# A change to a kernel

A Trainium2 kernel in Tile for eight cores. Each change is traced through the code before it is run; then its result is given, and at the end why.

## The reference

~~~python
import jax, jax.numpy as jnp
from jax import lax
import numpy as np
D_MODEL = 1024
BATCH = 1
SEQ = 1024
DEPTH = 1
N_META = 16
ROPE_THETA = 10000.0
EPS = 1e-6
BLOCK_Q = 128
MLA_HEADS = 8
MLA_Q_RANK = 256
MLA_KV_RANK = 128
MLA_NOPE_DIM = 64
MLA_ROPE_DIM = 32
MLA_QK_DIM = MLA_NOPE_DIM + MLA_ROPE_DIM
MLA_V_DIM = 64
DSA_HEADS = 8
DSA_HEAD_DIM = 64
IDX_HEADS = 8
IDX_DIM = 64
TOPK_MAX = 256
MIX_WIDTH = MLA_HEADS * MLA_V_DIM + DSA_HEADS * DSA_HEAD_DIM
IN_SIZES = (MLA_Q_RANK, MLA_KV_RANK, MLA_ROPE_DIM,
            DSA_HEADS * DSA_HEAD_DIM, DSA_HEADS * DSA_HEAD_DIM, DSA_HEADS * DSA_HEAD_DIM,
            IDX_HEADS * IDX_DIM, IDX_DIM, IDX_HEADS)
C_IN = sum(IN_SIZES)
D_FF_RAW = -(-8 * D_MODEL // 3)
D_FF = -(-D_FF_RAW // 256) * 256
kernel_name = 'hybrid_mla_dsa_meta_layer'
def rmsnorm(x, g):
    x32 = x.astype(jnp.float32)
    y = x32 * lax.rsqrt(jnp.mean(x32 * x32, axis=-1, keepdims=True) + EPS)
    return (y * g.astype(jnp.float32)).astype(x.dtype)
def rope(x, pos):
    half = x.shape[-1] // 2
    inv = jnp.power(ROPE_THETA, -jnp.arange(half, dtype=jnp.float32) / half)
    ang = pos.astype(jnp.float32)[:, None] * inv[None, :]
    cos = jnp.cos(ang)[:, None, :]
    sin = jnp.sin(ang)[:, None, :]
    x32 = x.astype(jnp.float32)
    x1, x2 = x32[..., :half], x32[..., half:]
    return jnp.concatenate([x1 * cos - x2 * sin, x2 * cos + x1 * sin], axis=-1).astype(x.dtype)
def to_blocks(a):
    b, tp = a.shape[0], a.shape[1]
    return a.reshape((b, tp // BLOCK_Q, BLOCK_Q) + a.shape[2:]).swapaxes(0, 1)
def from_blocks(a):
    a = a.swapaxes(0, 1)
    return a.reshape((a.shape[0], a.shape[1] * a.shape[2]) + a.shape[3:])
def causal_block_attention(q, k, v):
    tp = q.shape[1]
    scale = q.shape[-1] ** -0.5
    kpos = jnp.arange(tp)
    def one_block(args):
        qb, blk = args
        qpos = blk * BLOCK_Q + jnp.arange(BLOCK_Q)
        s = jnp.einsum('bqhd,bkhd->bhqk', qb, k, preferred_element_type=jnp.float32) * scale
        s = jnp.where((kpos[None, :] <= qpos[:, None])[None, None], s, -jnp.inf)
        p = jax.nn.softmax(s, axis=-1).astype(v.dtype)
        return jnp.einsum('bhqk,bkhd->bqhd', p, v)
    out = lax.map(one_block, (to_blocks(q), jnp.arange(tp // BLOCK_Q)))
    return from_blocks(out)
def indexed_sparse_attention(q, k, v, q_idx, k_idx, w_idx, topk):
    tp = q.shape[1]
    scale = q.shape[-1] ** -0.5
    idx_scale = IDX_DIM ** -0.5
    kpos = jnp.arange(tp)
    def one_block(args):
        qb, qib, wib, blk = args
        qpos = blk * BLOCK_Q + jnp.arange(BLOCK_Q)
        causal = kpos[None, :] <= qpos[:, None]
        logits = jnp.einsum('bqhd,bkd->bqhk', qib, k_idx, preferred_element_type=jnp.float32) * idx_scale
        score = jnp.einsum('bqh,bqhk->bqk', wib.astype(jnp.float32), jax.nn.relu(logits))
        score = jnp.where(causal[None], score, -jnp.inf)
        _, sel = lax.top_k(score, topk)
        valid = sel <= qpos[None, :, None]
        k_sel = jax.vmap(lambda kb, ib: kb[ib])(k, sel)
        v_sel = jax.vmap(lambda vb, ib: vb[ib])(v, sel)
        s = jnp.einsum('bqhd,bqkhd->bhqk', qb, k_sel, preferred_element_type=jnp.float32) * scale
        s = jnp.where(valid[:, None], s, -jnp.inf)
        p = jax.nn.softmax(s, axis=-1).astype(v.dtype)
        return jnp.einsum('bhqk,bqkhd->bqhd', p, v_sel)
    out = lax.map(one_block, (to_blocks(q), to_blocks(q_idx), to_blocks(w_idx), jnp.arange(tp // BLOCK_Q)))
    return from_blocks(out)
def hybrid_mixer(u, pos, topk, w_in, q_norm_g, w_uq, kv_norm_g, w_ukv, w_o):
    b, tp, _ = u.shape
    proj = u @ w_in
    splits = [int(v) for v in np.cumsum(IN_SIZES)[:-1]]
    c_q, c_kv, k_r, q_s, k_s, v_s, q_i, k_i, w_i = jnp.split(proj, splits, axis=-1)
    q = (rmsnorm(c_q, q_norm_g) @ w_uq).reshape(b, tp, MLA_HEADS, MLA_QK_DIM)
    q_mla = jnp.concatenate([q[..., :MLA_NOPE_DIM], rope(q[..., MLA_NOPE_DIM:], pos)], axis=-1)
    kv = (rmsnorm(c_kv, kv_norm_g) @ w_ukv).reshape(b, tp, MLA_HEADS, MLA_NOPE_DIM + MLA_V_DIM)
    k_rope = rope(k_r[:, :, None, :], pos)
    k_mla = jnp.concatenate([kv[..., :MLA_NOPE_DIM],
                             jnp.broadcast_to(k_rope, (b, tp, MLA_HEADS, MLA_ROPE_DIM))], axis=-1)
    v_mla = kv[..., MLA_NOPE_DIM:]
    o_mla = causal_block_attention(q_mla, k_mla, v_mla)
    q_s = rope(q_s.reshape(b, tp, DSA_HEADS, DSA_HEAD_DIM), pos)
    k_s = rope(k_s.reshape(b, tp, DSA_HEADS, DSA_HEAD_DIM), pos)
    v_s = v_s.reshape(b, tp, DSA_HEADS, DSA_HEAD_DIM)
    q_i = rope(q_i.reshape(b, tp, IDX_HEADS, IDX_DIM), pos)
    k_i = rope(k_i[:, :, None, :], pos)[:, :, 0, :]
    w_i = w_i * (IDX_HEADS ** -0.5)
    o_dsa = indexed_sparse_attention(q_s, k_s, v_s, q_i, k_i, w_i, topk)
    o = jnp.concatenate([o_mla.reshape(b, tp, MLA_HEADS * MLA_V_DIM),
                         o_dsa.reshape(b, tp, DSA_HEADS * DSA_HEAD_DIM)], axis=-1)
    return o @ w_o
def swiglu(u, w_gate, w_up, w_down):
    return (jax.nn.silu(u @ w_gate) * (u @ w_up)) @ w_down
def setup_float32(seed: int = 0) -> dict:
    key = jax.random.key(0)
    ks = jax.random.split(key, 16)
    f32 = jnp.float32
    def w(k, shape, fan_in):
        return jax.random.normal(k, shape, f32) * (fan_in ** -0.5)
    def g(k, shape):
        return 1.0 + 0.02 * jax.random.normal(k, shape, f32)
    return {
        'x': jax.random.normal(ks[0], (BATCH, SEQ, D_MODEL), f32),
        'meta_tokens': jax.random.normal(ks[1], (N_META, D_MODEL), f32),
        'attn_norm_g': g(ks[2], (DEPTH, D_MODEL)),
        'w_in': w(ks[3], (DEPTH, D_MODEL, C_IN), D_MODEL),
        'mla_q_norm_g': g(ks[4], (DEPTH, MLA_Q_RANK)),
        'w_uq': w(ks[5], (DEPTH, MLA_Q_RANK, MLA_HEADS * MLA_QK_DIM), MLA_Q_RANK),
        'mla_kv_norm_g': g(ks[6], (DEPTH, MLA_KV_RANK)),
        'w_ukv': w(ks[7], (DEPTH, MLA_KV_RANK, MLA_HEADS * (MLA_NOPE_DIM + MLA_V_DIM)), MLA_KV_RANK),
        'w_o': w(ks[8], (DEPTH, MIX_WIDTH, D_MODEL), MIX_WIDTH),
        'ffn_norm_g': g(ks[9], (DEPTH, D_MODEL)),
        'w_gate': w(ks[10], (DEPTH, D_MODEL, D_FF), D_MODEL),
        'w_up': w(ks[11], (DEPTH, D_MODEL, D_FF), D_MODEL),
        'w_down': w(ks[12], (DEPTH, D_FF, D_MODEL), D_FF),
        'final_norm_g': g(ks[13], (D_MODEL,)),
    }
def reference_float32(x, meta_tokens, attn_norm_g, w_in, mla_q_norm_g, w_uq, mla_kv_norm_g, w_ukv, w_o,
              ffn_norm_g, w_gate, w_up, w_down, final_norm_g):
    b, seq, _ = x.shape
    topk = min(TOPK_MAX, seq // 4)
    meta = jnp.broadcast_to(meta_tokens[None].astype(x.dtype), (b, N_META, D_MODEL))
    h = jnp.concatenate([meta, x], axis=1)
    t = h.shape[1]
    tp = -(-t // BLOCK_Q) * BLOCK_Q
    h = jnp.pad(h, ((0, 0), (0, tp - t), (0, 0)))
    pos = jnp.arange(tp, dtype=jnp.int32)
    for l in range(DEPTH):
        h = h + hybrid_mixer(rmsnorm(h, attn_norm_g[l]), pos, topk, w_in[l], mla_q_norm_g[l], w_uq[l],
                             mla_kv_norm_g[l], w_ukv[l], w_o[l])
        h = h + swiglu(rmsnorm(h, ffn_norm_g[l]), w_gate[l], w_up[l], w_down[l])
    h = rmsnorm(h, final_norm_g)
    return h[:, N_META:t]
_drawn_inputs = setup_float32
def setup_float32(seed=0):
    import zlib
    import numpy as np
    out = dict(_drawn_inputs(seed))
    spreads = {}
    factors = {'attn_norm_g': 5.028,
     'mla_q_norm_g': 8.0,
     'mla_kv_norm_g': 8.0,
     'ffn_norm_g': 3.887,
     'final_norm_g': 2.744}
    for name, (base, spread) in spreads.items():
        noise = np.random.default_rng([zlib.crc32(name.encode()), seed]).standard_normal(out[name].shape)
        drawn = base * np.exp(spread * noise) if base else spread * noise
        out[name] = __import__('jax').numpy.asarray(drawn.astype(out[name].dtype))
    for name, factor in factors.items():
        out[name] = (out[name] * factor).astype(out[name].dtype)
    return out
def setup_inputs():
    return {k: jnp.asarray(v).astype(jnp.bfloat16) for k, v in setup_float32(0).items()}
def reference(**inputs):
    out = reference_float32(**{k: v.astype(jnp.float32) for k, v in inputs.items()})
    return jax.tree.map(lambda v: v.astype(jnp.bfloat16), out)
~~~

## The kernel

This version passes the check below. Parts that the changes do not touch are left out, as marked.

~~~python
import ml_dtypes
import numpy as np
import concourse.bass as bass
from concourse import mybir
from concourse.libnrt import PhysicalAddress, get_dma_mask_from_physical, logical_to_physical_core_id
F32 = mybir.dt.float32
BF16 = mybir.dt.bfloat16
F16 = mybir.dt.float16
I32 = mybir.dt.int32
ALU = mybir.AluOpType
AF = mybir.ActivationFunctionType
AX = mybir.AxisListType
# ... lines 13 to 19 stand in the diff
    def cs(pos, half):
        inv = np.power(np.float32(10000.0), -np.arange(half, dtype=np.float32) / np.float32(half)).astype(np.float32)
        ang = (pos.astype(np.float32)[:, None] * inv[None, :]).astype(np.float32).astype(np.float64)
        return np.cos(ang), np.sin(ang)
    def rows(pos):
# ... lines 25 to 41 stand in the diff
    return main, meta
def kernel(tc, ins, outs):
    nc = tc.nc
    V, S, G, T, SY = nc.vector, nc.scalar, nc.gpsimd, nc.tensor, nc.sync
    x = ins["x"]
    w_in = ins["w_in"][0].rearrange("(k p) c -> p k c", p=128)
    tabs = _tables()
    t_main = nc.inline_tensor(tabs[0], name="tmain")
    t_meta = nc.inline_tensor(tabs[1], name="tmeta")
    t_eyeb = nc.inline_tensor(np.eye(128).astype(ml_dtypes.bfloat16), name="teyeb")
    t_eyeh = nc.inline_tensor(np.eye(128).astype(np.float16), name="teyeh")
    pid = SY.partition_id()
# ... lines 54 to 64 left out
    ):
        def f4(shape, dt=F32):
            return pf4.tile(shape, dt, name="f4", tag="f4")
        def f2(shape, dt=F32):
            return pf2.tile(shape, dt, name="f2", tag="f2")
        def b2(shape, dt=F16):
            return pb2.tile(shape, dt, name="b2", tag="b2")
        def W(shape):
            return pw.tile(shape, BF16, name="W", tag="W")
        def big(dt=F32, n=1024):
            return psb.tile([128, n], dt, name="big", tag="big")
        def sm(dt=F32, n=512):
            return pss.tile([128, n], dt, name="sm", tag="sm")
        def ac(dt=F32, n=512):
            return pss.tile([128, n], dt, name="ac", tag="ac")
        SYNC = mybir.DependencyInfo(mybir.DependencyClass.Sync, mybir.DependencyReason.DATA)
        def gate(dma, after):
# ... lines 82 to 88 stand in the diff
        g8 = cst.tile([8, 128], BF16, name="g8")
        w_ki = wt.tile([128, 8, 72], BF16, name="w_ki")
        w_qi = W([128, 8, 512])
        gkv = cst.tile([128, 128], BF16, name="gkv")
        gq = cst.tile([128, 256], BF16, name="gq")
        w_kvr = wt.tile([128, 8, 160], BF16, name="w_kvr")
        w_cqq = W([128, 3584])
        w_cq = w_cqq[:, 0:2048].rearrange("p (k c) -> p k c", k=8)
        w_uq = w_cqq[:, 2048:3584].rearrange("p (k c) -> p k c", k=2)
        w_ukv = wt.tile([128, 1024], BF16, name="w_ukv")
        SY.dma_start(out=xb[:], in_=x.rearrange("o (i c) d -> (o c) i d", c=8)[bass.ds(pid, 1), :, :].rearrange("o i d -> (o i) d"))
        SY.dma_start(out=w_ki[:], in_=w_in[:, :, 2464:2536])
        S.dma_start(out=eyeb[:], in_=t_eyeb[:, :])
        S.dma_start(out=g8[:], in_=ins["attn_norm_g"][0].rearrange("(k p) -> k p", p=128))
        S.dma_start(out=xmb[:], in_=ins["meta_tokens"][:, :])
# ... lines 104 to 106 left out
        S.activation(out=warm[:], in_=mhalf[:], func=AF.Square)
        SY.dma_start(out=tm[:], in_=t_main[bass.ds(pid, 1), :, :].rearrange("o i d -> (o i) d"))
        S.dma_start(out=eyeh[:], in_=t_eyeh[:, :])
        S.dma_start(out=tmm[:], in_=t_meta[:, :])
        for q in range(2):
            SY.dma_start(out=w_qi[:, :, 256 * q:256 * q + 256], in_=w_in[:, :, 1952 + 256 * q:2208 + 256 * q])
        SY.dma_start(out=w_kvr[:], in_=w_in[:, :, 256:416])
        S.dma_start(out=gkv[:], in_=ins["mla_kv_norm_g"][0:1, :].to_broadcast([128, 128]))
        S.dma_start(out=gq[:], in_=ins["mla_q_norm_g"][0:1, :].to_broadcast([128, 256]))
        SY.dma_start(out=w_cq, in_=w_in[:, :, 0:256])
        w_ks, w_vs, w_qs = W([128, 8, 512]), W([128, 8, 512]), W([128, 8, 512])
        gf = cst.tile([128, 1024], BF16, name="gf")
        gfin = cst.tile([128, 1024], BF16, name="gfin")
        junk = wk.tile([128, 1040], BF16, name="junk")
        junk2 = wk.tile([128, 1040], BF16, name="junk2")
# ... lines 122 to 124 left out
        st = cst.tile([128, 64], F32, name="st")
        stm = cst.tile([16, 16], F32, name="stm")
# ... lines 127 to 132 left out
        KIV = pw.tile([128, 2, 8, 256], F16, name="KIV", tag="W")
        KI, KV = KIV[:, 0], KIV[:, 1]
        KR = cst.tile([128, 8, 128], F16, name="KR")
        KS = pw.tile([128, 8, 512], F16, name="KS", tag="W")
        VS = W([128, 8, 512])
        w_o = [W([128, 4, 1024]) for _ in range(2)]
        kiM = cst.tile([128, 2, 16], F16, name="kiM")
        kvM = cst.tile([128, 256], F16, name="kvM")
        krM = cst.tile([128, 128], F16, name="krM")
        ksM = cst.tile([128, 4, 16], F16, name="ksM")
        vsM = cst.tile([128, 512], BF16, name="vsM")
        kiL = wk.tile([128, 256], F16, name="kiL")
        kvL = wk.tile([128, 256], F16, name="kvL")
        krL = wk.tile([128, 128], F16, name="krL")
        ksL = wk.tile([128, 512], F16, name="ksL")
        vsL = wk.tile([128, 512], BF16, name="vsL")
        qiT = wk.tile([128, 8, 128], F16, name="qiT", tag="qi2")
        cqT = wk.tile([128, 2, 128], F16, name="cqT")
        qT = wk.tile([128, 4, 8, 32], F16, name="qT")
        qaT = wk.tile([128, 4, 8, 32], F16, name="qaT")
        qsT = wk.tile([128, 4, 4, 2, 32], F16, name="qsT")
        wukT = wk.tile([64, 8, 128], BF16, name="wukT", tag="wk2")
        score = wk.tile([128, 1040], F32, name="score")
        mask = cst.tile([128, 1024], BF16, name="mask")
        sel = cst.tile([128, 4, 4, 32], BF16, name="sel")
        groups = [list(range(8))]
# ... lines 159 to 165 stand in the diff
            trig = cc.last_trigger
            cc.wait_inc(cc.sems[slot], 16, acquire=[dst])
            return trig
        SHUF = "R (b j) f -> S (R j) b f"
        G.memset(onesf[:], 1.0)
        dio = f4([128, 8, 8, 16], I32)
        G.iota(dio[:], pattern=[[128, 8], [1, 8], [8, 16]], base=0, channel_multiplier=-8)
        G.tensor_copy(sel[:], eyeb[:].rearrange("p (g q) -> p g q", g=4).unsqueeze(2).to_broadcast([128, 4, 4, 32]))
        pg = ac(BF16, 1024)
# ... lines 175 to 181 left out
        S.activation(out=junk[:, 0:1024], in_=xb[:], func=AF.Square, accum_out=st[:, 0:1])
# ... lines 183 to 190 left out
        def scaled_pe(r, n):
            V.tensor_scalar(out=diag[0:n, 0:n], in0=eyeh[0:n, 0:n], scalar1=r, scalar2=None, op0=ALU.mult)
            pr = ac()
            T.matmul(pr[:, 0:n], lhsT=onesf[0:n, :], rhs=diag[0:n, 0:n], start=True, stop=True)
            return pr
        def scaled(pr, src, n, lo):
            V.tensor_tensor(out=uf[:, :, lo:lo + n], in0=src, in1=pr[:, 0:n].unsqueeze(1).to_broadcast([128, 8, n]), op=ALU.mult)
        def proj(ps, w, lo, hi, both=False, meta=False, ks=range(8)):
            m = slice(128, 144) if meta else slice(0, 128)
            us = [uh, ul] if both else [uf]
            for k in ks:
                for j, u in enumerate(us):
                    T.matmul(ps, lhsT=u[:, k, m], rhs=w[:, k, lo:hi], start=(k == 0 and j == 0), stop=(k == 7 and j == len(us) - 1))
        def rope(out, src, nh, d, r, np_=128, tab=None, off=0, eng=None, add=None):
            tab = tm if tab is None else tab
            eng = eng or V
            h = d // 2
            o = off
            cos = tab[0:np_, o:o + d].unsqueeze(1).to_broadcast([np_, nh, d])
            ns = tab[0:np_, o + d:o + d + h].unsqueeze(1).to_broadcast([np_, nh, h])
            ps_ = tab[0:np_, o + d + h:o + 2 * d].unsqueeze(1).to_broadcast([np_, nh, h])
            A = f2([128, 512])
            B = f2([128, 512])
            Av = A[0:np_, 0:nh * d].rearrange("p (n d) -> p n d", n=nh)
            Bv = B[0:np_, 0:nh * d].rearrange("p (n d) -> p n d", n=nh)
            def mul(o_, i_, t_):
                if r is None:
                    eng.tensor_tensor(out=o_, in0=i_, in1=t_, op=ALU.mult)
                else:
                    eng.scalar_tensor_tensor(out=o_, in0=i_, scalar=r, in1=t_, op0=ALU.mult, op1=ALU.mult)
            mul(Av, src, cos)
            mul(Bv[:, :, 0:h], src[:, :, h:d], ns)
            mul(Bv[:, :, h:d], src[:, :, 0:h], ps_)
            (add or eng).tensor_tensor(out=out, in0=Av, in1=Bv, op=ALU.add)
        G.tensor_scalar(out=mask[:], in0=dio[:].rearrange("p a b c -> p (a b c)"), scalar1=tm[:, 192:193], scalar2=NEG, op0=ALU.is_gt, op1=ALU.mult)
        def split_hl(r, np_, eng):
            d = wk2.tile([128, 4, 64], F16, name="kid")
            rb = r[0:np_, :].unsqueeze(1).to_broadcast([np_, 2, 64])
            eng.tensor_copy(d[0:np_, 0:2, :], rb)
            eng.tensor_tensor(out=d[0:np_, 2:4, :], in0=rb, in1=d[0:np_, 0:2, :], op=ALU.subtract)
            return d
        def ki_T(d, np_, dst):
            p2 = sm(F16, 1024)
            dv = d[0:np_].rearrange("p a b -> p (a b)")
            for j in range(2):
                T.transpose(p2[:, j * np_:(j + 1) * np_], dv[:, j * 128:(j + 1) * 128], eyeh[0:np_, 0:np_])
            S.copy(out=dst, in_=p2[:, 0:2 * np_])
        def kv_a(ps, np_, meta, tab, so=2):
            ss = (stm if meta else st)
            S.activation(out=junk[0:np_, 0:128], in_=ps[0:np_, 0:128], func=AF.Square, accum_out=ss[0:np_, so:so + 1])
            kr = wk2.tile([128, 32], F32, name="krs")
            S.copy(out=kr[0:np_, :], in_=ps[0:np_, 128:160])
            r = wk2.tile([128, 32], F16, name="krr")
            rstd(ss[0:np_, so + 1:so + 2], ss[0:np_, so:so + 1], 128, np_)
            rope(r[0:np_, :].unsqueeze(1), kr[0:np_, :].unsqueeze(1), 1, 32, None, np_, tab, 128, eng=G)
            return r
        def kv_b(ps, np_, meta, dr, so=2):
            ss = (stm if meta else st)
            V.scalar_tensor_tensor(out=dr[0:np_, :], in0=ps[0:np_, 0:128], scalar=ss[0:np_, so + 1:so + 2], in1=gkv[0:np_, :], op0=ALU.mult, op1=ALU.mult)
        def kv_T(r, np_, dt, dr):
            p2 = sm(F16, 1024)
            T.transpose(p2[:, 0:np_], dr[0:np_, :], eyeh[0:np_, 0:np_])
            T.transpose(p2[64:96, 128:128 + np_], r[0:np_, :], eyeh[0:np_, 0:np_])
            S.copy(out=dt[:, 0:np_], in_=p2[:, 0:np_])
            S.copy(out=dt[64:96, 128:128 + np_], in_=p2[64:96, 128:128 + np_])
# ... lines 256 to 263 left out
        def qi_T(qd, hf):
            p2 = ac(F16, 1024)
            for h in range(4):
                T.transpose(p2[:, h * 128:(h + 1) * 128], qd[:, h, :], eyeh[:])
            S.copy(out=qiT[:, hf * 4:hf * 4 + 4, :].rearrange("p a b -> p (a b)"), in_=p2[:, 0:512])
        pmt = ac(BF16, 1024)
        for k in range(8):
            T.transpose(pmt[:, k * 16:(k + 1) * 16], xmb[:, k * 128:(k + 1) * 128], eyeb[0:16, 0:16])
        pki = sm()
# ... lines 273 to 278 stand in the diff
        ki_T(kd, 128, kiL[:])
        s_ki = send(0, KI, kiL[:])
        gate(SY.dma_start(out=w_uq, in_=ins["w_uq"][0].rearrange("(k p) c -> p k c", p=128)), s_ki)
        gate(SY.dma_start(out=w_ukv[:], in_=ins["w_ukv"][0]), s_ki)
        gate(SY.dma_start(out=w_ks[:], in_=w_in[:, :, 928:1440]), s_ki)
# ... lines 284 to 291 stand in the diff
        V.tensor_copy(uh[:, :, 128:144], tmt[:])
        V.tensor_tensor(out=ul[:, :, 128:144], in0=tmt[:], in1=uh[:, :, 128:144], op=ALU.subtract)
        G.memset(kvL[:], 0.0)
# ... lines 295 to 310 stand in the diff
        def KB(t, c0):
            return t[:, :, c0:c0 + 128].rearrange("p r (b j) -> p b r j", j=16)
        KIv = [KB(KI, 0), KB(KI, 128)]
        def idx_mm(h):
            pb = big()
            for half in range(2):
                for t in range(2):
                    T.matmul(pb[:, half * 512:(half + 1) * 512], lhsT=qiT[:, h, :], rhs=KIv[t][:, half * 4:half * 4 + 4], start=(t == 0), stop=(t == 1))
            return pb
        def idx_acc(h, pb):
            rl = f4([128, 1024])
            S.activation(out=rl[:], in_=pb[:], func=AF.Relu)
# ... lines 323 to 326 left out
        X = {}
# ... lines 328 to 332 left out
        def ff_load(n, after=None):
# ... lines 334 to 345 left out
        def c0():
            X["pc"] = ac()
            proj(X["pc"][:, 0:256], w_cq, 0, 256)
        def p0():
            S.activation(out=junk[:, 0:256], in_=X["pc"][:, 0:256], func=AF.Square, accum_out=st[:, 4:5])
            rstd(st[:, 5:6], st[:, 4:5], 256)
        def c1():
            X["pkv"] = sm()
            proj(X["pkv"][:, 0:160], w_kvr, 0, 160)
            qi_T(qd1, 1)
        def p1():
            X["krr"] = kv_a(X["pkv"], 128, False, tm)
# ... lines 358 to 431 stand in the diff
                cpo[h - 1]()
            idx_acc(h, pb)
            cpe[h]()
        Pb = []
        for par in range(2):
            row = []
            for g in range(4):
                n = 256 * (g + 1)
                t = wk.tile([128, n + 128], BF16, name=f"P{par}{g}")
                G.memset(t[:, n + 16:n + 128], 0.0)
# ... lines 442 to 475 left out
        def mla_oe(t):
            hg, g, p2 = t["hg"], t["g"], t["po"]
# ... lines 478 to 496 left out
        def dsa_od(t):
# ... lines 498 to 502 left out
            else:
                S.mul(out=ov, in_=iv, mul=t["su"])
        def dsa_oe(t):
            hg, g, p2 = t["hg"], t["g"], t["po"]
            for b in range(2):
                iv = p2[64 * b:64 * b + 64, 0:128].rearrange("p (a b q) -> p a b q", a=2, b=2)[:, :, b, :]
                (V.tensor_copy if t["last"] else S.copy)(out=oT[64 * b:64 * b + 64, 4 + 2 * hg:6 + 2 * hg, 32 * g:32 * g + 32], in_=iv)
        tiles = []
        for kind in range(2):
            for g in (3, 2, 1, 0):
                for hg in range(2):
                    n_ = len(tiles)
# ... lines 515 to 526 stand in the diff
                tiles[8 * kind + hg]["m9"] = m9[:, hg, :]
                tiles[8 * kind + hg]["n9"] = n2[:, hg:hg + 1]
        def s_S(t):
            t["ps"] = ac() if t["last"] else big()
            (dsa_s if t["kind"] else mla_s)(t["ps"], t["hg"], t["g"])
            if t["g"] < 3:
                (dsa_m if t["kind"] else mla_m)(t["ps"][:, t["n"]:t["n"] + 16], t["hg"], t["g"])
        def s_max(t):
            n = t["n"]
            if t["g"] < 3:
                V.tensor_reduce(out=t["nm"], in_=t["ps"][:, 0:n + 16], axis=AX.X, op=ALU.max, negate=True)
# ... lines 538 to 547 left out
        def s_sum(t):
            if t["g"] == 3:
                V.tensor_tensor(out=t["su"], in0=t["su"], in1=t["su2"], op=ALU.add)
            V.reciprocal(t["su"], t["su"])
        def s_T(t):
            nb = t["nb"]
            split = [nb] if nb <= 5 else [(nb + 1) // 2, nb // 2]
            t["pp"] = []
            i0 = 0
            for ns in split:
                pp = sm(BF16, 1024)
                for i in range(ns):
                    b = i0 + i
                    T.transpose(pp[:, i * 128:(i + 1) * 128], t["P"][:, b * 128:b * 128 + 128], eyeb[:])
                t["pp"].append((pp, i0, ns))
                i0 += ns
        def s_Te(t, k, eng):
            if k == 0:
                t["pT"] = wk2.tile([128, 9, 128], BF16, name="pT")
            if k < len(t["pp"]):
                pp, i0, ns = t["pp"][k]
                (S.copy if eng is S else V.tensor_copy)(out=t["pT"][:, i0:i0 + ns, :].rearrange("p a b -> p (a b)"), in_=pp[:, 0:ns * 128])
        def s_PV(t):
            (dsa_pv if t["kind"] else mla_pv)(t)
        def s_od(t):
            (dsa_od if t["kind"] else mla_od)(t)
        def s_O(t):
            t["po"] = sm(BF16, 1024)
# ... lines 576 to 618 stand in the diff
            V.scalar_tensor_tensor(out=o8[:], in0=o8[:], scalar=1.0, in1=v8[:], op0=ALU.mult, op1=ALU.mult, accum_out=tv[:, 6:7])
            V.tensor_scalar(out=tv[:, 6:7], in0=tv[:, 6:7], scalar1=-1.0e29, scalar2=None, op0=ALU.max)
            V.tensor_scalar(out=dmask[:], in0=score[:], scalar1=tv[:, 6:7], scalar2=NEG, op0=ALU.is_lt, op1=ALU.mult)
        def meta_cols(w):
            ps = sm()
            for k in range(8):
                for q in range(4):
                    T.matmul(ps[32 * q:32 * q + 32, 0:128], lhsT=uf[:, k, 128:160], rhs=w[:, k, 128 * q:128 * q + 128], start=(k == 0), stop=(k == 7), tile_position=(0, 32 * q))
            return ps
        def ks_proj():
            pks = ac()
            proj(pks[:], w_ks, 0, 512)
            ksr = f2([128, 512])
            S.copy(out=ksr[:], in_=pks[:])
            X["ksq"] = b2([128, 8, 64])
            rope(X["ksq"][:], ksr[:].rearrange("p (n d) -> p n d", n=8), 8, 64, None, eng=G)
        def vs_proj():
            pvs = ac()
            proj(pvs[:], w_vs, 0, 512)
            S.copy(out=vsL[:], in_=pvs[:])
            X["s_vs"] = send(4, VS[:], vsL[:], SHUF, sizes={"b": 8})
# ... lines 640 to 691 left out
        def acc_sq(half, so):
# ... lines 693 to 695 left out
            else:
                V.scalar_tensor_tensor(out=st[:, so:so + 1], in0=st[:, so + 1:so + 2], scalar=1.0 / 1024, in1=st[:, so:so + 1], op0=ALU.mult, op1=ALU.add)
                G.tensor_tensor(out=st[:, so:so + 1], in0=st[:, so:so + 1], in1=mhalf[:], op=ALU.pow)
        def half_proj(fin, w):
            ps = []
            def a():
                ps.append(ac())
                proj(ps[0][:], w, 0, 512, ks=range(4))
            def b():
                proj(ps[0][:], w, 0, 512, ks=range(4, 8))
                fin(ps[0])
            return a, b
        qs_a, qs_b = half_proj(qs_fin, w_qs)
# ... lines 709 to 745 stand in the diff
                s_exp(tiles[i + 1])
            if i:
                s_O(tiles[i - 1])
                s_oe(tiles[i - 1])
            s_PV(t)
# ... lines 751 to 756 stand in the diff
        out_proj(1, [4, 5])
        s_O(tiles[15])
        s_oe(tiles[15])
        cc_cm.__exit__(None, None, None)
        def rows_T(half):
            p2 = sm(BF16, 1024)
            for k in range(4):
                T.transpose(p2[:, k * 128:(k + 1) * 128], hg[:, half * 512 + k * 128:half * 512 + (k + 1) * 128], eyeb[:])
            (V.tensor_copy if half else S.copy)(out=hgT[:, 4 * half:4 * half + 4, :].rearrange("p a b -> p (a b)"), in_=p2[:, 0:512])
# ... lines 766 to 769 left out
        S.activation(out=warm[:], in_=tiles[15]["su"], func=AF.Silu)
# ... lines 771 to 774 left out
        V.tensor_scalar(out=diag[:], in0=eyeh[:], scalar1=st[:, 20:21], scalar2=None, op0=ALU.mult)
# ... lines 776 to 787 left out
        def ff_act(i):
            b0, nb = groups_ff[i]
            pg, pu = pgu.pop(i)
# ... lines 791 to 808 left out
        S.copy(out=Rb[:], in_=pr[:, 0:128])
# ... lines 810 to 827 left out
        S.mul(out=yo[:, 0:512], in_=y[:], mul=st[:, 24:25])
        V.scalar_tensor_tensor(out=yo[:, 512:1024], in0=acc[1][:, 0:512], scalar=st[:, 24:25], in1=gfin[:, 512:1024], op0=ALU.mult, op1=ALU.mult)
        o_v = outs[0][0].rearrange("(i r) d -> i r d", r=8)
        SY.dma_start(out=o_v[:, 0, :], in_=yo[:])
        ms.__exit__(None, None, None)
        with tc.collective(replica_groups=groups, shared_outs=[e[:] for e in every], sems=3) as c2:
            for arm in tc.SwitchCoreId([ET.Pool], n=128):
# ... lines 835 to 838 left out
                if rank == 0:
                    c2.wait_entry_barrier(synchronizes=[])
                for i, (c0, c1) in enumerate(pieces):
                    if rank:
                        c2.remote_dma(every[i][:, rank - 1, :], yo[:, c0:c1], remote_sem=c2.sems[i], pid=to.pnc, routing_id=to.rid, dma_engine_mask=masks[rank])
                    else:
                        c2.wait_inc(c2.sems[i], sum(m.bit_count() for m in masks[1:]), acquire=[every[i][:]])
            for i, (c0, c1) in enumerate(pieces):
                SY.dma_start(out=o_v[:, 1:8, c0:c1], in_=every[i][:])
~~~

## The check

Each version is built for the chip and then run in the instruction-level simulator with its race detector on. The run must end, and the outputs must be finite and agree with the reference within bounds. A version can fail by a data race, a semaphore race, a deadlock, NaN or inf, wrong values, a read of memory that it has not written, or a refusal by the build. The simulator fills memory that was never written with NaN and refuses most reads of bytes that still belong to an earlier tile. Tile gives a tile its slot at its first write; tiles of one tag take their slots in the order in which the code first writes them, while other ready work may be reordered; a deadlock over slots is found when the kernel is built. The race detector takes semaphore waits and drains, with what follows from them, as order. Queue order serves between TensorE's matmuls and transposes, except in the row-tile case below; on another engine it does not order a compute instruction's write after an earlier compute instruction's read, whatever the distance. It also counts as data races, when nothing orders them, two engines on one PSUM bank and 32-partition quadrant, reads included; two matmuls from different row tiles of one tiling mode into one bank and quadrant; and two Pool instructions in which different Q7 cores both read or both write the same 16 partitions, the cores being counted from each operand's start partition. A wait on an engine's compute instruction covers its earlier compute instructions. Most reads of SBUF or PSUM bytes last written under another tensor's name are refused, padding included.

## Change 1, to the kernel above

~~~diff
--- before.py
+++ after.py
@@ -13,7 +13,7 @@
 NEG = -1.0e30
 EPS = 1e-6
 NCORE = 8
-NROUND = 7
+NROUND = 11
 def input_shard_spec():
     return {}
 def _tables():
@@ -25,17 +25,11 @@
         c, s = cs(pos, 32)
         c16, s16 = cs(pos, 16)
         return np.concatenate([c, c, -s, s, c16, c16, -s16, s16], axis=1)
-    main = np.zeros((NCORE, 128, 320), np.float32)
+    main = np.zeros((NCORE, 128, 256), np.float32)
     for c in range(NCORE):
         main[c, :, :192] = rows(16 + 8 * np.arange(128) + c)
         main[c, :, 192] = c
-        main[c, :, 240:248] = np.arange(1, 9)
-        sz = [2.0 / 3.0 ** (n + 1) for n in range(NROUND)]
-        main[c, :, 256:258] = (1 + sz[0], -(1 + 2 * sz[0]))
-        for n in range(NROUND):
-            main[c, :, 258 + 2 * n:260 + 2 * n] = (sz[n], -sz[n])
-            d = (0.0, sz[n]) if n == NROUND - 1 else (sz[n + 1] - sz[n], 2 * (sz[n] - sz[n + 1]))
-            main[c, :, 288 + 2 * n:290 + 2 * n] = d
+        main[c, :, 240:248] = np.arange(1, 9) - 0.5
     meta = np.zeros((128, 256), np.float32)
     for q in range(4):
         meta[32 * q:32 * q + 16, :192] = rows(np.arange(16))
@@ -82,7 +76,7 @@
             tc.add_manual_dep(dma.ins, after.ins.name, SYNC, reason="queue order")
         xb = cst.tile([128, 1024], BF16, name="xb")
         xmb = f2([16, 1024], BF16)
-        tm = cst.tile([128, 320], F32, name="tm")
+        tm = cst.tile([128, 256], F32, name="tm")
         tmm = cst.tile([128, 256], F32, name="tmm")
         eyeb = cst.tile([128, 128], BF16, name="eyeb")
         eyeh = cst.tile([128, 128], F16, name="eyeh")
@@ -159,7 +153,7 @@
         cc_cm = tc.collective(replica_groups=groups, shared_outs=[KIV[:], KR[:], KS[:], VS[:]], sems=5)
         cc = cc_cm.__enter__()
         ET = mybir.EngineType
-        ms = tc.manual_schedule(engines={ET.PE, ET.DVE, ET.Activation})
+        ms = tc.manual_schedule(engines={ET.PE, ET.DVE, ET.Activation, ET.Pool})
         ms.__enter__()
         def send(slot, dst, src, pat="R p f -> S p R f", **kw):
             cc.remote_dma_broadcast_einops(dst, src, remote_sem=cc.sems[slot], repeat=pat, **kw)
@@ -273,6 +267,8 @@
         proj(pki[:, 0:72], w_ki, 0, 72, both=True)
         pq0 = ac()
         proj(pq0[:, 0:256], w_qi, 0, 256, both=True, ks=range(4))
+        junkm = f2([16, 1024], BF16)
+        S.activation(out=junkm[:], in_=xmb[:], func=AF.Square, accum_out=stm[:, 0:1])
         kir = wk2.tile([128, 64], F32, name="kir")
         rope(kir[:].unsqueeze(1), pki[:, 0:64].unsqueeze(1), 1, 64, st[:, 1:2])
         kd = split_hl(kir, 128, V)
@@ -284,8 +280,6 @@
         gate(SY.dma_start(out=w_vs[:], in_=w_in[:, :, 1440:1952]), s_ki)
         proj(pq0[:, 0:256], w_qi, 0, 256, both=True, ks=range(4, 8))
         V.tensor_scalar(out=st[:, 8:16], in0=pki[:, 64:72], scalar1=(8 ** -0.5) * 0.125, scalar2=st[:, 1:2], op0=ALU.mult, op1=ALU.mult)
-        junkm = f2([16, 1024], BF16)
-        S.activation(out=junkm[:], in_=xmb[:], func=AF.Square, accum_out=stm[:, 0:1])
         rstd(stm[:, 1:2], stm[:, 0:1], 1024, 16)
         tmt = f2([128, 8, 16])
         V.tensor_tensor(out=tmt[:], in0=pmt[:, 0:128].rearrange("p (k c) -> p k c", k=8), in1=gT[:].unsqueeze(2).to_broadcast([128, 8, 16]), op=ALU.mult)
@@ -295,16 +289,14 @@
         G.memset(uf[:, :, 144:160], 0.0)
         G.memset(kvM[:], 0.0)
         G.memset(krM[:], 0.0)
+        pq1 = sm()
+        proj(pq1[:, 0:256], w_qi, 256, 512, both=True, ks=range(4))
         pr = scaled_pe(st[:, 1:2], 128)
+        proj(pq1[:, 0:256], w_qi, 256, 512, both=True, ks=range(4, 8))
         qr0, qd0 = qi_rows(pq0)
         qi_lo(qr0, qd0)
-        pq1 = sm()
-        proj(pq1[:, 0:256], w_qi, 256, 512, both=True, ks=range(4))
         qi_T(qd0, 0)
-        proj(pq1[:, 0:256], w_qi, 256, 512, both=True, ks=range(4, 8))
         scaled(pr, tt[:], 128, 0)
-        prm = scaled_pe(stm[:, 1:2], 16)
-        scaled(prm, tmt[:], 16, 128)
         qr1, qd1 = qi_rows(pq1)
         qi_lo(qr1, qd1)
         G.memset(qT[96:128], 0.0)
@@ -358,74 +350,77 @@
             X["cqn"] = wk.tile([128, 256], F16, name="cqn")
             V.scalar_tensor_tensor(out=X["cqn"][:], in0=X["pc"][:, 0:256], scalar=st[:, 5:6], in1=gq[:], op0=ALU.mult, op1=ALU.mult)
         def c2():
+            prm = scaled_pe(stm[:, 1:2], 16)
+            scaled(prm, tmt[:], 16, 128)
+            X["pki"] = ac()
+            proj(X["pki"][0:16, 0:72], w_ki, 0, 72, both=True, meta=True)
+        def p2():
+            kv_b(X["pkv"], 128, False, krL)
+            X["kis"] = wk2.tile([128, 64], F32, name="kir")
+            S.mul(out=X["kis"][0:16, :], in_=X["pki"][0:16, 0:64], mul=stm[:, 1:2])
+            kr = wk2.tile([128, 64], F32, name="kirr")
+            rope(kr[0:16, :].unsqueeze(1), X["kis"][0:16, :].unsqueeze(1), 1, 64, None, 16, tmm, eng=G)
+            X["kdm"] = split_hl(kr, 16, G)
+        def c3():
             X["pcq"] = sm(F16, 1024)
             for k in range(2):
                 T.transpose(X["pcq"][:, k * 128:(k + 1) * 128], X["cqn"][:, k * 128:(k + 1) * 128], eyeh[:])
             X["puk"] = ac(BF16, 1024)
             for h in range(8):
                 T.transpose(X["puk"][:, h * 128:(h + 1) * 128], w_ukv[:, h * 128:(h + 1) * 128], eyeb[:])
-        def p2():
-            kv_b(X["pkv"], 128, False, krL)
+        def p3():
             S.copy(out=cqT[:].rearrange("p a b -> p (a b)"), in_=X["pcq"][:, 0:256])
             S.copy(out=wukT[:].rearrange("p a b -> p (a b)"), in_=X["puk"][0:64, :])
-        def c3():
+        def c4():
+            kv_T(X["krr"], 128, kvL, krL)
+            send(1, KV, kvL[:])
+            s_kr = send(2, KR[:], krL[:], SHUF, sizes={"b": 8})
+            gate(SY.dma_start(out=w_qs[:], in_=w_in[:, :, 416:928]), s_kr)
+            for i in range(2):
+                gate(SY.dma_start(out=w_o[i][:], in_=ins["w_o"][0].rearrange("(k p) c -> p k c", p=128)[:, 4 * i:4 * i + 4, :]), s_kr)
+            X["pkm"] = sm()
+            proj(X["pkm"][0:16, 0:160], w_kvr, 0, 160, meta=True)
+        def p4():
+            X["krm"] = kv_a(X["pkm"], 16, True, tmm)
+        def c5():
             X["pu"] = []
             for mk, h0, h1 in ((sm, 0, 5), (ac, 5, 8)):
                 ps = mk()
                 X["pu"].append(ps)
                 for k in range(2):
                     T.matmul(ps[:, 0:96 * (h1 - h0)], lhsT=cqT[:, k, :], rhs=w_uq[:, k, 96 * h0:96 * h1], start=(k == 0), stop=(k == 1))
-            kv_T(X["krr"], 128, kvL, krL)
-            send(1, KV, kvL[:])
-            s_kr = send(2, KR[:], krL[:], SHUF, sizes={"b": 8})
-            gate(SY.dma_start(out=w_qs[:], in_=w_in[:, :, 416:928]), s_kr)
-            for i in range(2):
-                gate(SY.dma_start(out=w_o[i][:], in_=ins["w_o"][0].rearrange("(k p) c -> p k c", p=128)[:, 4 * i:4 * i + 4, :]), s_kr)
-        def p3():
-            X["qm"] = wk.tile([128, 8, 96], F16, name="qm")
-            for ps, h0, h1 in ((X["pu"][0], 0, 5), (X["pu"][1], 5, 8)):
-                v = ps[:, 0:96 * (h1 - h0)].rearrange("p (n d) -> p n d", n=h1 - h0)
-                rope(X["qm"][:, h0:h1, 64:96], v[:, :, 64:96], h1 - h0, 32, None, 128, tm, 128)
-                S.copy(out=X["qm"][:, h0:h1, 0:64], in_=v[:, :, 0:64])
-        def c4():
-            X["pki"] = ac()
-            proj(X["pki"][0:16, 0:72], w_ki, 0, 72, both=True, meta=True)
-        def p4():
-            X["kis"] = wk2.tile([128, 64], F32, name="kir")
-            S.mul(out=X["kis"][0:16, :], in_=X["pki"][0:16, 0:64], mul=stm[:, 1:2])
-            kr = wk2.tile([128, 64], F32, name="kirr")
-            rope(kr[0:16, :].unsqueeze(1), X["kis"][0:16, :].unsqueeze(1), 1, 64, None, 16, tmm, eng=G)
-            X["kdm"] = split_hl(kr, 16, G)
-        def c5():
+        def p5():
+            qms = [wk.tile([128, h1 - h0, 96], F16, name=f"qm{h0}") for h0, h1 in ((0, 5), (5, 8))]
+            X["qm"] = [qms[0][:, h] for h in range(5)] + [qms[1][:, h] for h in range(3)]
+            vs = [ps[:, 0:96 * n].rearrange("p (n d) -> p n d", n=n) for ps, n in zip(X["pu"], (5, 3))]
+            for qm, v in zip(qms, vs):
+                S.copy(out=qm[:, :, 0:64], in_=v[:, :, 0:64])
+            for qm, v, n in zip(qms, vs, (5, 3)):
+                rope(qm[:, :, 64:96], v[:, :, 64:96], n, 32, None, 128, tm, 128)
+            kv_b(X["pkm"], 16, True, krM)
+        def c6():
+            ki_T(X["kdm"], 16, kiM[:].rearrange("p a b -> p (a b)"))
+            kv_T(X["krm"], 16, kvM, krM)
+        def c7():
             pq = ac(F16, 1024)
             for h in range(8):
-                T.transpose(pq[0:96, h * 128:(h + 1) * 128], X["qm"][:, h, :], eyeh[:])
+                T.transpose(pq[0:96, h * 128:(h + 1) * 128], X["qm"][h], eyeh[:])
+            pm = ac()
+            for h in range(8):
+                for t in range(2):
+                    T.matmul(pm[:, h * 16:(h + 1) * 16], lhsT=qiT[:, h, :], rhs=kiM[:, t, :], start=(t == 0), stop=(t == 1))
             S.mul(out=qT[0:96], in_=pq[0:96, :].rearrange("p (h g q) -> p g h q", h=8, g=4), mul=96 ** -0.5)
-            X["pkm"] = sm()
-            proj(X["pkm"][0:16, 0:160], w_kvr, 0, 160, meta=True)
-        def p5():
-            X["krm"] = kv_a(X["pkm"], 16, True, tmm)
-        def c6():
+            rm = wk.tile([128, 8, 16], F32, name="rm")
+            S.activation(out=rm[:].rearrange("p a b -> p (a b)"), in_=pm[:, 0:128], func=AF.Relu)
+            V.tensor_tensor(out=rm[:], in0=rm[:], in1=st[:, 8:16].unsqueeze(2).to_broadcast([128, 8, 16]), op=ALU.mult)
+            V.tensor_reduce(out=score[:, 1024:1040], in_=rm[:].rearrange("p a b -> p b a"), axis=AX.X, op=ALU.add)
             for mk, h0 in ((ac, 0), (sm, 4)):
                 pa = mk()
                 for h in range(4):
                     T.matmul(pa[:, h * 128:(h + 1) * 128], lhsT=wukT[:, h0 + h, :], rhs=qT[0:64, :, h0 + h, :], start=True, stop=True)
                 S.copy(out=qaT[:, :, h0:h0 + 4, :], in_=pa[:].rearrange("p (h g q) -> p g h q", h=4, g=4))
-        def p6():
-            kv_b(X["pkm"], 16, True, krM)
-        def c7():
-            ki_T(X["kdm"], 16, kiM[:].rearrange("p a b -> p (a b)"))
-            pm = ac()
-            for h in range(8):
-                for t in range(2):
-                    T.matmul(pm[:, h * 16:(h + 1) * 16], lhsT=qiT[:, h, :], rhs=kiM[:, t, :], start=(t == 0), stop=(t == 1))
-            rm = wk.tile([128, 8, 16], F32, name="rm")
-            S.activation(out=rm[:].rearrange("p a b -> p (a b)"), in_=pm[:, 0:128], func=AF.Relu)
-            V.tensor_tensor(out=rm[:], in0=rm[:], in1=st[:, 8:16].unsqueeze(2).to_broadcast([128, 8, 16]), op=ALU.mult)
-            V.tensor_reduce(out=score[:, 1024:1040], in_=rm[:].rearrange("p a b -> p b a"), axis=AX.X, op=ALU.add)
-            kv_T(X["krm"], 16, kvM, krM)
         cpe = [c0, c1, c2, c3, c4, c5, c6, c7]
-        cpo = [p0, p1, p2, p3, p4, p5, p6]
+        cpo = [p0, p1, p2, p3, p4, p5, lambda: None]
         for h in range(8):
             pb = idx_mm(h)
             if h:
@@ -515,12 +510,14 @@
                     tiles.append(dict(kind=kind, hg=hg, g=g, n=256 * (g + 1), nb=2 * g + 3, P=Pb[hg][g], last=n_ >= 14,
                                       nm=sm_t[:, 4 * n_:4 * n_ + 1], nm2=sm_t[:, 4 * n_ + 1:4 * n_ + 2],
                                       su=sm_t[:, 4 * n_ + 2:4 * n_ + 3], su2=sm_t[:, 4 * n_ + 3:4 * n_ + 4]))
-        def meta3(kind):
+        def meta3_pe(kind):
             p9 = ac()
-            m9 = wk2.tile([128, 2, 16], F32, name="m9")
+            m9 = X["m9"] = wk2.tile([128, 2, 16], F32, name="m9")
             for hg in range(2):
                 (dsa_m if kind else mla_m)(p9[:, 16 * hg:16 * hg + 16], hg, 3)
             S.copy(out=m9[:].rearrange("p a b -> p (a b)"), in_=p9[:, 0:32])
+        def meta3_v(kind):
+            m9 = X["m9"]
             n2 = wk2.tile([128, 2], F32, name="n9")
             V.tensor_reduce(out=n2[:], in_=m9[:], axis=AX.X, op=ALU.max, negate=True)
             for hg in range(2):
@@ -576,43 +573,41 @@
             T.transpose(t["po"][:, 0:128], t["od"][:], eyeb[:])
         def s_oe(t):
             (dsa_oe if t["kind"] else mla_oe)(t)
-        A = st[:, 16:17]
-        stp = cst.tile([128, 64], F32, name="stp")
-        cur = cst.tile([128, 2 * NROUND + 2], F32, name="cur")
-        nxt = cst.tile([128, 2 * NROUND], F32, name="nxt")
+        A, A2, rA, top, thr = (st[:, c:c + 1] for c in (16, 17, 18, 19, 28))
+        s16 = wk.tile([128, 1040], F16, name="s16")
+        tb = cst.tile([128, 2 * NROUND + 2], F32, name="tb")
         tv = cst.tile([128, 8], F32, name="tv")
-        cn = cst.tile([128, 2 * NROUND], F32, name="cn")
+        cn = cst.tile([128, NROUND], F32, name="cn")
         def topk_begin():
             V.tensor_reduce(out=A, in_=score[:], axis=AX.X, op=ALU.max, apply_absolute_value=True)
-            V.tensor_scalar(out=A, in0=A, scalar1=1.0001, scalar2=1e-20, op0=ALU.mult, op1=ALU.add)
-            V.tensor_scalar(out=st[:, 17:18], in0=A, scalar1=2.0, scalar2=None, op0=ALU.mult)
-            V.tensor_scalar(out=score[:, 1024:1040], in0=score[:, 1024:1040], scalar1=st[:, 17:18], scalar2=None, op0=ALU.add)
-            V.tensor_scalar(out=cur[:, 0:2], in0=tm[:, 256:258], scalar1=A, scalar2=None, op0=ALU.mult)
-            V.scalar_tensor_tensor(out=score[:, 0:1024], in0=score[:, 0:1024], scalar=st[:, 17:18], in1=mask[:], op0=ALU.add, op1=ALU.add)
-            V.tensor_scalar(out=stp[:], in0=tm[:, 256:320], scalar1=A, scalar2=None, op0=ALU.mult)
+            V.tensor_scalar(out=A, in0=A, scalar1=1.001, scalar2=1e-20, op0=ALU.mult, op1=ALU.add)
+            V.memset(tb[:, 0:1], 0.0)
+            V.tensor_scalar(out=A2, in0=A, scalar1=2.0, scalar2=None, op0=ALU.mult)
+            V.reciprocal(rA, A)
+            V.tensor_scalar(out=score[:, 1024:1040], in0=score[:, 1024:1040], scalar1=A2, scalar2=None, op0=ALU.add)
+            V.scalar_tensor_tensor(out=score[:, 0:1024], in0=score[:, 0:1024], scalar=A2, in1=mask[:], op0=ALU.add, op1=ALU.add)
+            V.tensor_scalar(out=s16[:], in0=score[:], scalar1=rA, scalar2=-2.0, op0=ALU.mult, op1=ALU.add)
+            V.tensor_scalar(out=s16[:], in0=s16[:], scalar1=-4.0, scalar2=None, op0=ALU.max)
         def topk_count(n):
-            S.activation(out=junk2[:], in_=score[:], func=AF.Sign, bias=cur[:, 2 * n + 1:2 * n + 2], accum_out=cn[:, 2 * n + 1:2 * n + 2])
-            V.tensor_scalar(out=junk[:], in0=score[:], scalar1=cur[:, 2 * n:2 * n + 1], scalar2=None, op0=ALU.is_ge, op1=ALU.add, accum_out=cn[:, 2 * n:2 * n + 1])
+            V.tensor_scalar(out=junk[:], in0=s16[:], scalar1=tb[:, n:n + 1], scalar2=None, op0=ALU.is_ge, op1=ALU.add, accum_out=cn[:, n:n + 1])
         def topk_a(n):
-            c1 = cn[:, 2 * n:2 * n + 1]
-            V.tensor_tensor(out=nxt[:, 2 * n:2 * n + 2], in0=cur[:, 2 * n:2 * n + 2], in1=stp[:, 32 + 2 * n:34 + 2 * n], op=ALU.add)
-            V.tensor_scalar(out=c1, in0=c1, scalar1=255.5, scalar2=None, op0=ALU.is_ge)
+            V.tensor_scalar(out=cn[:, n:n + 1], in0=cn[:, n:n + 1], scalar1=255.5, scalar2=2.0 ** -n, op0=ALU.is_ge, op1=ALU.mult)
         def topk_b(n):
-            c1, c2 = cn[:, 2 * n:2 * n + 1], cn[:, 2 * n + 1:2 * n + 2]
-            V.tensor_scalar(out=c2, in0=c2, scalar1=511.0 - 1040.0, scalar2=c1, op0=ALU.is_ge, op1=ALU.add)
-        def topk_c(n):
-            c2 = cn[:, 2 * n + 1:2 * n + 2]
-            V.scalar_tensor_tensor(out=cur[:, 2 * n + 2:2 * n + 4], in0=stp[:, 2 + 2 * n:4 + 2 * n], scalar=c2, in1=nxt[:, 2 * n:2 * n + 2], op0=ALU.mult, op1=ALU.add)
-        top, ntop = cur[:, 2 * NROUND:2 * NROUND + 1], cur[:, 2 * NROUND + 1:2 * NROUND + 2]
+            if n < NROUND - 1:
+                V.tensor_scalar(out=tb[:, n + 1:n + 2], in0=cn[:, n:n + 1], scalar1=tb[:, n:n + 1], scalar2=-(2.0 ** -(n + 1)), op0=ALU.add, op1=ALU.add)
+            else:
+                V.tensor_scalar(out=top, in0=cn[:, n:n + 1], scalar1=tb[:, n:n + 1], scalar2=2.0, op0=ALU.add, op1=ALU.add)
+                V.tensor_scalar(out=top, in0=top, scalar1=A, scalar2=None, op0=ALU.mult)
         def topk_finish_a():
-            S.activation(out=junk2[:], in_=score[:], func=AF.Sign, bias=ntop, accum_out=tv[:, 4:5])
+            V.tensor_scalar(out=thr, in0=top, scalar1=-1.0, scalar2=None, op0=ALU.mult)
             X["cand"] = pf4.tile([128, 1040], F32, name="f4", tag="f4")
             V.scalar_tensor_tensor(out=X["cand"][:], in0=score[:], scalar=top, in1=score[:], op0=ALU.is_lt, op1=ALU.mult)
+            S.activation(out=junk2[:], in_=score[:], func=AF.Sign, bias=thr, accum_out=tv[:, 4:5])
         def topk_finish_b():
             v8 = cst.tile([128, 8], F32, name="v8")
             V.max(out=v8[:], in_=X["cand"][:])
             V.tensor_scalar(out=tv[:, 5:6], in0=tv[:, 4:5], scalar1=-0.5, scalar2=256.0 - 520.0, op0=ALU.mult, op1=ALU.add)
-            V.tensor_scalar(out=tv[:, 5:6], in0=tv[:, 5:6], scalar1=8.0, scalar2=0.5, op0=ALU.min, op1=ALU.add)
+            V.tensor_scalar(out=tv[:, 5:6], in0=tv[:, 5:6], scalar1=8.0, scalar2=1.0, op0=ALU.min, op1=ALU.max)
             o8 = cst.tile([128, 8], F32, name="o8")
             V.tensor_scalar(out=o8[:], in0=tm[:, 240:248], scalar1=tv[:, 5:6], scalar2=None, op0=ALU.is_le)
             V.scalar_tensor_tensor(out=o8[:, 0:7], in0=o8[:, 1:8], scalar=-1.0, in1=o8[:, 0:7], op0=ALU.mult, op1=ALU.add)
@@ -709,37 +704,43 @@
         fill = {0: [qs_a], 1: [qs_b, ks_T], 2: [ks_meta], 3: [vs_meta], 4: [qs_T], 9: [mla_up],
                 12: [lambda: add_x(0), lambda: out_proj(0, [0])], 13: [lambda: out_proj(0, [1, 2, 3])],
                 14: [lambda: add_x(1), lambda: out_proj(1, [0, 1])], 15: [lambda: out_proj(1, [2, 3])]}
+        def rnd(n):
+            topk_count(n)
+            topk_a(n)
+        topk_begin()
         s_S(tiles[0])
-        meta3(0)
-        topk_begin()
-        topk_count(0)
+        meta3_pe(0)
+        s_S(tiles[1])
+        ks_proj()
+        rnd(0)
+        meta3_v(0)
+        topk_b(0)
         s_max(tiles[0])
-        s_S(tiles[1])
         s_exp(tiles[0])
-        topk_a(0)
-        topk_b(0)
-        ks_proj()
-        topk_c(0)
+        rnd(1)
+        vs_proj()
         s_max(tiles[1])
-        vs_proj()
+        topk_b(1)
         for i, t in enumerate(tiles):
-            rnd = i + 1 if i < 6 else None
-            if rnd:
-                topk_count(rnd)
-                topk_a(rnd)
-            elif i == 6:
+            ns = [2 * i + 2, 2 * i + 3] if i < 4 else [10] if i == 4 else []
+            ve = V if i >= 4 else S
+            s_T(t)
+            if ns:
+                rnd(ns[0])
+            if i == 5:
+                topk_finish_b()
+            s_Te(t, 0, ve)
+            s_Te(t, 1, V if i >= 8 else S)
+            s_sum(t)
+            if ns:
+                topk_b(ns[0])
+            if i == 4:
                 topk_finish_a()
-            s_T(t)
-            s_Te(t, 0, V)
-            s_Te(t, 1, V if i >= 8 else S)
-            if rnd:
-                topk_b(rnd)
-            s_sum(t)
-            if rnd:
-                topk_c(rnd)
-            elif i == 6:
-                topk_finish_b()
-                meta3(1)
+            if i == 6:
+                meta3_pe(1)
+                meta3_v(1)
+            if len(ns) > 1:
+                rnd(ns[1])
             if i + 2 < 16:
                 s_S(tiles[i + 2])
             if i + 1 < 16:
@@ -751,6 +752,8 @@
             s_od(t)
             if i + 2 < 16:
                 s_max(tiles[i + 2])
+            if len(ns) > 1:
+                topk_b(ns[1])
             for f in fill.get(i, []):
                 f()
         out_proj(0, [4, 5])
~~~

### Trace

1. Hunks in order.
 - `NROUND` goes from 7 to 11, the table `tm` shrinks to 256 columns, and columns 240:248 hold 0.5..7.5.
 - Pool joins `manual_schedule`.
 - `junkm` (tag f2) moves ahead of the first `rope`. `pq1` (tag sm) moves ahead of `pr`, and `prm`/`scaled` move into `c2`.
 - Stages `c2`–`c7` and `p2`–`p6` are redistributed, and `qm` becomes two tiles.
 - `meta3` splits into a PE part and a Vector part.
 - Top-k becomes an 11-round bisection over an fp16 copy `s16`, with new `tb`, a narrower `cn`, and `st` columns 16, 17, 18, 19 and 28.
 - The main loop interleaves two rounds per tile.

2. Table. Former readers of columns 256 and up were `stp` and `cur`; both are deleted. Columns 192 and 240:248 stay inside 256 columns. Both `t_main` and `tm` now have 256 columns, so the DMA shapes agree.

3. Early projections. Is a slot held in a cycle? `pki` (sm) is last read by the `st[:, 8:16]` instruction, and the `p2` of `ki_T` by its copy; both precede `pq1` in the code. `pr` (ac) is read by `scaled(pr, tt...)`, after `qi_T(qd0, 0)` takes another ac tile. `pq0` is read by `qi_rows(pq0)` before that, so two ac slots suffice. `junkm` now precedes the A and B of `rope` in tag f2; its only access is one ScalarE instruction that needs no later f2 tile.

4. Meta columns. Does anything read `uf[:, :, 128:144]` before `c2` writes it? `pki` meta in `c2` takes `uh`/`ul`, written earlier. `pkm` in `c4` takes `uf` with `meta=True`, after `scaled(prm, tmt[:], 16, 128)` in `c2`. `meta_cols` is called later still, and columns 144:160 come from the memset. Every read has its writer first.

5. Stages, run by hand. Trip h runs `cpo[h-1]`, then `idx_acc`, then `cpe[h]`.
 - h=2: p1 makes `cqn`; c2 makes `pki`.
 - h=3: p2 writes `krL` and `kdm`; c3 transposes `cqn`.
 - h=4: p3 writes `cqT` and `wukT`; c4 sends `kvL` and `krL`, then fills `pkm`.
 - h=5: p4 writes `stm[:, 2:4]` and `krm`; c5 fills `pu`.
 - h=6: p5 builds both `qm` parts and `krM`; c6 writes `kiM` and `kvM`.
 - h=7: the empty p6; c7 reads `qm`, `kiM` and `wukT`.
 Seven entries of `cpo` match h=1..7. For sm, `pkm` and `pu[0]` coexist and both end in p5; c6 then takes sm tiles whose copies follow at once. For ac, `pq`, `pm` and `pa` are each read before a third tile is required.

6. Weight slots. `w_o` loads now stand in `c4`, while `w_uq` inside `w_cqq` is read in `c5`. Could `w_o` wait for the `w_cqq` slot while `c5` waits for `w_o`? `c5` needs only `cqT` and `w_uq`, and the load sits on SY, which is not manually ordered. A late load delays `out_proj` but closes no cycle.

7. Pool in program order. Pool work includes the f2 tiles of `rope(..., eng=G)`, `split_hl`, memsets, and possibly the `send` traffic. Sends occur in the order 0, 1, 2, 4, 3 on every core alike; `remote_dma_broadcast_einops` is issued before its own `wait_inc`. The Q7 rule of the Trainium skill (consecutive Pool instructions are no barrier between cores) is not newly touched: the printed Pool operands of these ropes start at partition 0.

8. Bisection values. `tb[0]=0`. Round 0: cn is 1 or 0, so tb[1] is 0.5 or -0.5. Round 1: cn is 0.5 or 0, less 0.25. Round 9 writes `tb[:, 10:11]`. Round 10 gives `top = cn + tb + 2`, the upper end of an interval 2^-10 wide, times A. Rounds are called 0 and 1 before the loop, 2i+2 and 2i+3 for i=0..3, and 10 at i=4. Each `topk_b(n)` precedes `rnd(n+1)`; `topk_b(9)` ends trip 3. `topk_finish_a` follows `topk_b(10)`.

9. Does fp16 rounding break the rank? Rounding is monotone, and thresholds are multiples of 2^-10 in [-1, 1], so a score at or above `top` also counts in `s16`, save for fp32 rounding. The count above `top` is therefore below 256. The remaining interval is slightly above 2^-10; the old ternary one was 2/2187 = 9.1e-4, about equal. Eight candidates remain a comparable allowance. `o8` with j-0.5 <= max(need, 1) selects the same entry as the old need+0.5 against j. For rows with fewer than 256 valid keys, `top` settles near 1.001·A, and the threshold becomes 0 or -1e29 or a value that keeps the valid keys within the allowance.

10. Masked entries. `score` holds about -1e30 there. `out=s16[:], in0=score[:], scalar1=rA, scalar2=-2.0` writes that quotient to fp16, which goes beyond 65504. Does this write an infinity? Possibly -inf, or a saturated value; the Trainium skill does not say how the write converts. The following `op0=ALU.max` with -4.0 turns either into -4, and `is_ge` then counts zero. No multiplication by zero stands between, so no NaN arises and no later tensor carries it. Whether an intermediate infinity alone is refused is not shown; this is the open risk.

11. Operands. `cn` and `tb` scalars are fp32 [128, 1]. The accumulator output stays fp32. `s16`, `tb` and `cn` are written before being read. `s16` adds 2080 bytes; `stp`, `cur`, `nxt` and 64 columns of `tm` give back some 600. The total cannot be formed. Columns 19 and 28 of `st` may appear in left-out lines, but `top` and `thr` are read close after their writes.

12. `meta3` and the loop. `meta3_v(0)` precedes `s_max(tiles[0])`, giving `m9` and `n9` to tiles 0 and 1. At i=6 both halves precede `s_S(tiles[8])` and `s_max(tiles[8])`. `topk_finish_b` at i=5 writes `dmask` before tile 8 can be exponentiated. The names `rnd` and `ns` do not collide with the local `ns` elsewhere.

13. Forecast: no order, slot or value fault follows from the printed lines. The riskiest new access is the fp16 write of masked scores, closed for values by the `max` with -4.0. Residual risk is infinity on the way, then a slot cycle from Pool ordering. A pass is the likelier result.

Verdict before the run: it passes the check (chance of passing: 63 in 100).

### Result

The version produced NaN or inf.

~~~text
concourse.bass_interp.WorkerFailure: Worker process crashed during simulation: 1 (exit code 1), 2 (exit code 1), 3 (exit code 1), 4 (exit code 1), 5 (exit code 1), 6 (exit code 1), 7 (exit code 1), 8 (exit code 1)
Worker 1 raised bass_rust.NonfiniteError: s16_637 has 65920 nonfinite elements, 49.519230769230774%
(The other workers' errors are in this exception's `raised`, and on stderr.)
~~~

## Trying a fix

Step 10 found it, its open risk. `s16_637` is the message's name for `s16`: 65920 of its 128 x 1040 elements, 49.5 percent, are the causally masked entries whose -1e30 quotient left fp16 range. They must stay finite at the first write; a later `max` comes too late.

~~~diff
--- before.py
+++ after.py
@@ -585,8 +585,8 @@
             V.tensor_scalar(out=A2, in0=A, scalar1=2.0, scalar2=None, op0=ALU.mult)
             V.reciprocal(rA, A)
+            V.tensor_scalar(out=s16[:], in0=score[:], scalar1=rA, scalar2=None, op0=ALU.mult)
             V.tensor_scalar(out=score[:, 1024:1040], in0=score[:, 1024:1040], scalar1=A2, scalar2=None, op0=ALU.add)
             V.scalar_tensor_tensor(out=score[:, 0:1024], in0=score[:, 0:1024], scalar=A2, in1=mask[:], op0=ALU.add, op1=ALU.add)
-            V.tensor_scalar(out=s16[:], in0=score[:], scalar1=rA, scalar2=-2.0, op0=ALU.mult, op1=ALU.add)
-            V.tensor_scalar(out=s16[:], in0=s16[:], scalar1=-4.0, scalar2=None, op0=ALU.max)
+            V.scalar_tensor_tensor(out=s16[:, 0:1024], in0=mask[:], scalar=4.0e-30, in1=s16[:, 0:1024], op0=ALU.mult, op1=ALU.add)
         def topk_count(n):
             V.tensor_scalar(out=junk[:], in0=s16[:], scalar1=tb[:, n:n + 1], scalar2=None, op0=ALU.is_ge, op1=ALU.add, accum_out=cn[:, n:n + 1])
~~~

`A` is the largest magnitude over all raw scores, so the first write lies within -1 to 1. The scaled mask then adds 0 or about -4, leaving masked entries between -5 and -3, below every threshold. No tile or instruction is added. The unshifted quotient can differ from `score` by fp32 rounding near a threshold, a negligible rank risk. A value or ordering fault in the later stages, hidden by this early stop, weighs more. Chance of passing: 77 in 100.

The patched version passed the check.

The run confirms that `s16` stays finite and that the outputs agree; no run on a chip was made. The patch cures the fault, because the mask now enters `s16` already scaled to about -4. It adds no ordering. It gives up deriving `s16` from the shifted `score`, so the two can differ by fp32 rounding at a threshold; the pass does not measure that margin. No second printed place puts masked scores into fp16.

## Why change 1 failed

The rule fits the message: an infinity in an fp16 tile that the next Vector instruction reads as fp16 ends the run, whatever that instruction makes of it. Before the change, the printed lines held masked scores in fp32 tiles such as `score` and `X["cand"]`, and the mask value itself in bf16 `mask`, never in an `F16` tile. On a chip, if the first write stores -inf or a saturated value, the next `max` gives -4 before `is_ge` reads it.

The trace in hindsight. Step 10 reached the place and stopped short. It noted that the quotient "goes beyond 65504", then reasoned about values downstream and ended with "Whether an intermediate infinity alone is refused is not shown". The check's own list names "NaN or inf" as a way to fail, apart from its demand that the outputs be finite, so an intermediate infinity had to be counted as a likely failure. Step 13 called the write closed "for values by the `max` with -4.0", though that `max` is a later instruction reading the tile already written. It kept "infinity on the way" as a residual risk, yet its forecast that no value fault follows was false.

What would have shown it: both ALU slots of the first instruction are spent on multiply and add, so the clamp cannot act before the narrowing, and the mask covers about half the entries on each core. Step 10 left "a saturated value" open; the run shows that the simulator stores a nonfinite one. The patched version needs no clamp, since each of its two writes to `s16` is bounded by its own operands.

Step 11's "some 600" bytes is 632 from the printed shapes, and 548 net once `tb` and the narrower `cn` are included; nothing turns on it.

To carry over. When a change copies masked data into fp16, check that the value is already in range at the narrowing write, by a clamp in the same instruction or by a scaled mask, since this check refuses an infinity in an intermediate tile that the next instruction reads as fp16, even if that instruction removes it.
